# A change to a kernel

A Trainium2 kernel in raw Bass. Each change is traced through the code before it is run; then its result is given, and at the end why.

## The inputs

From the reference program:

~~~python
D_MODEL = 1024
BATCH = 1
SEQ = 256
DEPTH = 2
GRID_W = 64
CTX_LEN = 256
NA_HEAD_DIM = 64
NA_HEADS = (D_MODEL // 2) // NA_HEAD_DIM
NA_WIDTH = NA_HEADS * NA_HEAD_DIM
NA_KH = 8
NA_KW = 16
ML_HEAD_DIM = 128
ML_HEADS = (D_MODEL // 2) // ML_HEAD_DIM
ML_WIDTH = ML_HEADS * ML_HEAD_DIM
ML_CHUNK = 128
ML_GATE_CAP = 15.0
AB_IN_WIDTH = 3 * NA_WIDTH + 4 * ML_WIDTH + 4 * ML_HEADS
RW_HEAD_DIM = 64
RW_HEADS = D_MODEL // RW_HEAD_DIM
RW_DECAY_LORA = 64
RW_AAA_LORA = 64
RW_GATE_LORA = 160
RW_GN_EPS = 64e-5
D_FF = 4 * D_MODEL
ROPE_BASE = 10000.0
NORM_EPS = 1e-6
DEPTH_2 = 1
CHUNK = 64
CONV_K = 4
GDN_HEADS = D_MODEL // 128
GDN_DK = 128
GDN_DV = 128
GDN_QK = GDN_HEADS * GDN_DK
GDN_V = GDN_HEADS * GDN_DV
GDN_CONV_CH = 2 * GDN_QK + GDN_V
SSD_P = 64
SSD_HEADS = D_MODEL // SSD_P
SSD_G = 2
SSD_N = 128
SSD_INNER = SSD_HEADS * SSD_P
SSD_BC = SSD_G * SSD_N
SSD_CONV_CH = SSD_INNER + 2 * SSD_BC
MIX_WIDTH = GDN_V + SSD_INNER
N_EXPERTS = 32
TOP_K = 4
D_FF_2 = D_MODEL
def setup_inputs(seed=0):
    out = dict(first_inputs(seed))
    for name, value in second_inputs(seed + 1).items():
        if name != "x":
            out[name + "_2"] = value
    return out
def setup_inputs(seed=0):
    import zlib
    import numpy as np
    out = dict(_drawn_inputs(seed))
    spreads = {}
    factors = {'na_q_norm': 8.0,
     'na_k_norm': 8.0,
     'na_rpb': 8.0,
     'ml_head_norm': 3.933,
     'rw_w1': 8.0,
     'rw_w2': 8.0,
     'rw_a0': 3.806,
     'rw_lnx_w': 3.173,
     'rw_lnx_b': 6.42,
     'norm2_g_2': 3.041,
     'ssd_d_2': 8.0}
    for name, (base, spread) in spreads.items():
        noise = np.random.default_rng([zlib.crc32(name.encode()), seed]).standard_normal(out[name].shape)
        drawn = base * np.exp(spread * noise) if base else spread * noise
        out[name] = jnp.asarray(drawn.astype(out[name].dtype))
    for name, factor in factors.items():
        out[name] = (out[name] * factor).astype(out[name].dtype)
    return out
~~~

## The kernel

This version passes the check below. Parts that the changes do not touch are left out, as marked.

~~~python
import math
from contextlib import ExitStack
import numpy as np
import concourse.bass as bass
from concourse import mybir
F32 = mybir.dt.float32
U32 = mybir.dt.uint32
I32 = mybir.dt.int32
BF16 = mybir.dt.bfloat16
F32R = mybir.dt.float32r
ALU = mybir.AluOpType
ACT = mybir.ActivationFunctionType
# ... lines 13 to 38 left out
LEVELS = 7
# ... lines 40 to 63 left out
HALF_LEVELS = LEVELS - 1
N_SMALL = C2_LVL + 2 * HALF_LEVELS
def chunk_table():
# ... lines 67 to 69 left out
    for level in range(HALF_LEVELS):
# ... lines 71 to 134 left out
        self.plan, self.after = [], []
# ... lines 136 to 155 left out
    def take(self, pe):
        i = self.used
        pe.wait_ge(self.loaded[i % SLOTS], 16 * (i // SLOTS + 1))
        self.used += 1
        return self.view(i)
# ... lines 161 to 206 left out
    def take(self, pe, k):
        pe.wait_ge(self.s_low, k + 1)
        return self.parts(k)
# ... lines 210 to 229 left out
        banks = ph.ps("bank", [P, 8, 512])
# ... lines 231 to 513 left out
def turn(g, name, jobs, after=None):
# ... lines 515 to 562 left out
        banks = ph.ps("bank", [P, 8, 512])
# ... lines 564 to 770 left out
def attention(g, proj, qT, kT, catT, bm):
# ... lines 772 to 776 left out
    with Phase(g, "attn") as ph:
# ... lines 778 to 781 left out
        S = ph.ps("scores", [P, 3, 2, 512])
# ... lines 783 to 791 left out
        with nc.Block() as block:
            @block.vector
            def _(dve):
                ch = Chain(dve, own)
                v = nc.vector
                def top(u):
# ... lines 798 to 800 left out
                    if q < 2:
                        lat = S[:, u % 3, :, 256:512]
                        ch.link(v.tensor_tensor(lat, lat, bm[:, 2 * p:2 * p + 2, q, :], ALU.add))
# ... lines 804 to 1212 left out
        banks = ph.ps("bank", [P, BANKS, 512])
# ... lines 1214 to 1428 left out
def rw_chunks(g, scr, low_w, low_a, w2, a2, ctab, b16, pick, rows, y, coef, tables, s_stored):
    nc = g.nc
    M8 = KT
    with Phase(g, "rwkv") as ph:
# ... lines 1433 to 1449 left out
        s_sw, s_sa, s_pc, s_ei, s_at, s_ea = n("w"), n("a"), n("chunk_decay"), n("exp_in"), n("cum_before"), n("exp_a")
# ... lines 1451 to 1460 left out
        lat = lambda i: steps[i][1] >= 2
# ... lines 1462 to 1488 left out
        with nc.Block() as block:
            @block.sync
            def _(sync):
                for i, (d, t) in enumerate(steps):
                    if i:
                        sync.wait_ge(s_til, i)
                    for q, name in enumerate(("k", "kk", "r")):
                        if i == 0:
                            continue
                        if name == "r" and not lat(i):
# ... lines 1499 to 1505 left out
                    if i >= 2 and lat(i - 2):
                        sync.wait_ge(s_y0[1], sum(lat(j) for j in range(i - 1)))
# ... lines 1508 to 1512 left out
            def _(pool):
# ... lines 1514 to 1516 left out
                for i, (d, t) in enumerate(steps):
                    masks = [(m, l) for m in (RB, RK) for l in range(2)] if lat(i) else []
                    incl = small(C2_UP if d == 0 else C2_LO)
                    for k in range(1, HALF_LEVELS):
                        for l in range(2):
                            take(s_l[l] if k == 1 else s_t[l])
                            v.tensor_tensor(Lo[l][:, :, :], L[l][:, :, :],
                                            rep(small(C2_LVL + HALF_LEVELS * d + k), M8), ALU.mult).then_inc(s_lo[l], 1)
# ... lines 1525 to 1531 left out
            def _(pe):
# ... lines 1533 to 1567 left out
                def products(i):
                    A, B, K, R = range(4)
                    jobs = ((A, B, 0, s_pl), (K, A, 3, s_pm), (B, R, 1, s_prb), (K, R, 2, s_prk))
                    for lhs, rh, q, s in jobs[:4 if lat(i) else 2]:
# ... lines 1572 to 1577 left out
                def first_level(i, l):
                    take(s_x0[l])
                    take(s_l[l])
                    if lat(i):
# ... lines 1582 to 1602 left out
                def level_yx(k, l):
# ... lines 1604 to 1609 left out
                    if k < HALF_LEVELS - 1:
# ... lines 1611 to 1621 left out
                def solve(i, l):
                    take(s_yc[l])
                    for m in range(M8):
                        for c in range(2):
                            mm = nc.tensor.matmul(banks[l][cs(c), 0, m * CH:m * CH + CH], Y_of(HALF_LEVELS - 1, l, m)[cs(c), :],
                                                  lanes(at[i % 2][:, :])[cs(c), m, l, :], start=True, stop=True)
                    mm.then_inc(s_w[l], 1)
                    take(s_mvc[l])
                    for m in range(M8):
                        for c in range(2):
                            mm = nc.tensor.matmul(banks[l][cs(c), 2, m * CH:m * CH + CH], Y_of(HALF_LEVELS - 1, l, m)[cs(c), :],
                                                  L[l][cs(c), m, :], start=True, stop=True)
                    mm.then_inc(s_u[l], 1)
                def carry(i):
                    b, k, v = (lanes(x) for x in (bt[i % 2][:, :], kt_[i % 2][:, :], vs[i % 2]))
                    w = lanes(at[i % 2][:, :])
                    for l in range(2):
                        take(s_wc[l])
                    for m in range(M8):
                        for c, l in QUADS:
                            mm = nc.tensor.matmul(banks[c][cs(l), 1, m * CH:m * CH + CH], w[cs(c), m, l, :], b[cs(c), m, l, :],
                                                  start=True, stop=True)
                            if m == M8 - 1 and c != l:
                                mm.then_inc(s_pt[c], 1)
                    for m in range(M8):
                        for c, l in QUADS:
                            if m == 0 and c == l:
                                take(s_uc[l])
                            nc.tensor.matmul(banks[c][cs(l), 3, m * CH:m * CH + CH], b[cs(c), m, l, :], L[l][cs(c), m, :],
                                             start=(m == 0), stop=False, skip_group_check=True)
                    for m in range(M8):
                        for c, l in QUADS:
                            mm = nc.tensor.matmul(banks[c][cs(l), 3, m * CH:m * CH + CH], k[cs(c), m, l, :], v[cs(c), m, l, :],
                                                  start=False, stop=True, skip_group_check=True)
                            if m == M8 - 1 and c != l:
                                mm.then_inc(s_g[c], 1)
                def read(i):
                    w, v = lanes(at[i % 2][:, :]), lanes(vs[i % 2])
                    take(s_mask, 4)
                    for m in range(M8):
                        for c, l in QUADS:
                            mm = nc.tensor.matmul(banks[c][cs(l), 0, m * CH:m * CH + CH], w[cs(c), m, l, :], RB[l][cs(c), m, :],
                                                  start=True, stop=True)
                            if m == M8 - 1 and c != l:
                                mm.then_inc(s_qt[c], 1)
                    for l in range(2):
                        for m in range(M8):
                            for c in range(2):
                                nc.tensor.matmul(banks[l][cs(c), 2, m * CH:m * CH + CH], RB[l][cs(c), m, :],
                                                 L[l][cs(c), m, :], start=(m == 0), stop=False, skip_group_check=True)
                        for m in range(M8):
                            for c in range(2):
                                mm = nc.tensor.matmul(banks[l][cs(c), 2, m * CH:m * CH + CH], RK[l][cs(c), m, :],
                                                      v[cs(c), m, l, :], start=False, stop=False, skip_group_check=True)
                        mm.then_inc(s_y0[l], 1)
                def chunk(i, j):
                    c = order(i)[j]
                    s = st[(2 * i + j) % 3]
                    if not (j and last_of_dir(i)):
                        take(s_ptc[c])
                        if j:
                            take(s_s)
                        for m in range(M8):
                            for l in range(2):
                                mm = nc.tensor.matmul(banks[c][cs(l), 1, m * CH:m * CH + CH], X[c][cs(l), m, :], s[cs(l), m, :],
                                                      start=True, stop=True)
                        mm.then_inc(s_ch, 1)
                    else:
                        take(s_ptc[c])
                        take(s_s)
                    if lat(i):
                        take(s_qtc[c])
                        if not j:
                            for l in range(2):
                                take(s_y0[l])
                        for m in range(M8):
                            for l in range(2):
                                mm = nc.tensor.matmul(banks[l][cs(c), 2, m * CH:m * CH + CH], Lo[c][cs(l), m, :], s[cs(l), m, :],
                                                      start=False, stop=True, skip_group_check=True)
                                if j and m == M8 - 1:
                                    mm.then_inc(s_y[l], 1)
                tables["w2"].wait(pe)
                logits(0, 0)
                tables["a2"].wait(pe)
                logits(0, 1)
# ... lines 1707 to 1712 stand in the diff
                    if q >= 2:
                        turned(0, q - 2, q - 1)
                    turn_in(0, q)
                turned(0, nq - 2, nq)
                for i in range(N):
                    nxt = i + 1 < N
                    take(s_s)
                    products(i)
                    first_level(i, 0)
                    first_level(i, 1)
                    for l in range(2):
                        take(s_m[l])
                    if nxt:
                        logits(i + 1, 0)
                    for k in range(1, HALF_LEVELS):
                        level_t(k, 0)
                        level_t(k, 1)
                        if nxt and k == 1:
                            logits(i + 1, 1)
                        if nxt and k == 2:
# ... lines 1733 to 1744 stand in the diff
                    for l in range(2):
                        solve(i, l)
                    carry(i)
                    if lat(i):
                        read(i)
                    chunk(i, 0)
                    for c in range(2):
                        take(s_gc[c])
                    nq = (4 if lat(i + 1) else 3) if nxt else 0
                    if nxt:
                        take(s_til)
                        turn_in(i + 1, 0)
                    chunk(i, 1)
                    for q in range(1, nq):
                        if q >= 2:
                            turned(i + 1, q - 2, q - 1)
                        turn_in(i + 1, q)
                    if nxt:
                        turned(i + 1, nq - 2, nq)
                    if lat(i):
                        for l in range(2):
                            take(s_yo[l])
            @block.scalar
            def _(act):
                take = Take(act)
                exp_of = lambda q: tr[:, q, :, :].rearrange("p a b -> p (a b)")
                def sigmoid(i, which):
                    dst, s, done = ((at, s_wl, s_sw), (bt, s_al, s_sa))[which]
                    for j in range(2):
                        take(s)
                        nc.scalar.activation(dst[i % 2][:, j * 512:j * 512 + 512], banks[j][:, 3, :], ACT.Sigmoid).then_inc(done, 1)
                def decay(i):
                    take(s_tot)
                    nc.scalar.activation(pc[i % 2][:, :, :], banks[0][:, 3, 0:16].rearrange("p (a b) -> p a b", b=2),
                                         ACT.Exp, scale=-DECAY).then_inc(s_pc, 1)
                def exps(i):
                    for j in range(2):
                        take(s_cum)
                        sl = slice(j * 512, j * 512 + 512)
                        nc.scalar.activation(exp_of(1)[:, sl], banks[j][:, 3, :], ACT.Exp, scale=DECAY).then_inc(s_ei, 1)
                        if lat(i):
                            nc.scalar.activation(exp_of(2)[:, sl], banks[j][:, 3, :], ACT.Exp, scale=-DECAY).then_inc(s_ei, 1)
                def exp_a(i):
                    take(s_at)
                    nc.scalar.activation(exp_of(0), at[i % 2][:, :], ACT.Exp, scale=-DECAY).then_inc(s_ea, 1)
                def turned(i, first, last):
                    for q in range(first, last):
                        take(s_tr, 2)
                        nc.scalar.copy(tr[:, q, 4:8, :], banks[1][:, (3, 0)[q % 2], :].rearrange("p (a b) -> p a b", a=4))\
                            .then_inc(s_tra, 1)
                def copy(dst, src, ready, done):
                    take(ready)
                    nc.scalar.copy(dst, heads(src)).then_inc(done, 1)
                for name in ("w2", "a2", "masks"):
                    tables[name].issue(act)
                act.dma_start(ldk[:, K_, :], scr["k"][steps[0][1]]).then_inc(s_ldk, 16)
                act.dma_start(ldk[:, KK_, :], scr["kk"][steps[0][1]]).then_inc(s_ldk, 16)
                tables["ka"].issue(act)
                sigmoid(0, 0)
                act.dma_start(vs[0], scr["v"][steps[0][1]]).then_inc(s_ldv, 16)
                tables["rk"].issue(act)
                sigmoid(0, 1)
                decay(0)
                exps(0)
                exp_a(0)
                turned(0, 0, 4 if lat(0) else 3)
                for i in range(N):
                    nxt = i + 1 < N
                    if lat(i):
                        for l in range(2):
                            copy(RB[l][:, :, :], banks[l][:, 1, :], s_prb[l], s_rb[l])
                            copy(RK[l][:, :, :], banks[l][:, 2, :], s_prk[l], s_rk[l])
                    for l in range(2):
                        take(s_yr[l])
                        nc.scalar.copy(pair(X[l][:, :, :]), x_both(l)).then_inc(s_xc[l], 1)
                    if nxt:
                        sigmoid(i + 1, 0)
                    for k in range(1, HALF_LEVELS):
                        if nxt:
                            if k == 1:
                                sigmoid(i + 1, 1)
                            if k == 2:
# ... lines 1827 to 1833 stand in the diff
                            nc.scalar.copy(pair(Y[l][:, :, :]), banks[l][:, 1:3, 256:512]).then_inc(s_yc[l], 1)
                            if k < HALF_LEVELS - 1:
                                nc.scalar.copy(pair(X[l][:, :, :]), x_both(l)).then_inc(s_xc[l], 1)
                    for l in range(2):
                        copy(L[l][:, :, :], banks[l][:, 3, :], s_mv[l], s_mvc[l])
                    for l in range(2):
                        copy(lanes(at[i % 2][:, :])[:, :, l, :], banks[l][:, 0, :], s_w[l], s_wc[l])
                    for c in range(2):
                        copy(T[c][:, :, :], banks[c][:, 3, :], s_g[c], s_gc[c])
                    if nxt:
                        turned(i + 1, 0, 4 if lat(i + 1) else 3)
            @block.vector
            def _(dve):
                ch, take = Chain(dve, own), Take(dve)
                v = nc.vector
                def mix_k(i):
                    k = kt_[i % 2][:, :]
                    take(s_sa, 2)
                    take(s_ldk, 16 * (3 if lat(i) else 2))
                    if i == 0:
                        tables["ka"].wait(dve)
                        tables["masks"].wait(dve)
                    ch.link(v.scalar_tensor_tensor(out=k, in0=bt[i % 2][:, :], scalar=-1.0, in1=rows["ka"],
                                                   op0=ALU.add, op1=ALU.mult))
                    ch.link(v.scalar_tensor_tensor(out=k, in0=k, scalar=1.0, in1=ldk[:, K_, :],
                                                   op0=ALU.add, op1=ALU.mult))
                def mix_b(i):
                    ch.link(v.tensor_tensor(bt[i % 2][:, :], bt[i % 2][:, :], ldk[:, KK_, :], ALU.mult))
                def bonus_first(i):
                    ch.link(v.tensor_tensor(rt[:, :], ldk[:, R_, :], kt_[i % 2][:, :], ALU.mult))
                def bonus(i):
                    d, t = steps[i]
                    if i == 2:
                        tables["rk"].wait(dve)
                    ch.link(v.tensor_tensor(rt[:, :], rt[:, :], rows["rk"], ALU.mult))
                    ch.link(v.tensor_reduce(coef[:, d, t - 2, :], rt[:, :].rearrange("p (h d) -> p h d", h=RW_H), AX.X, ALU.add))
                def before(i):
                    for j in range(2):
                        take(s_ei, 2 if lat(i) else 1)
                        sl = slice(j * 512, j * 512 + 512)
                        ch.mark(v.tensor_tensor(at[i % 2][:, sl], banks[j][:, 3, :], at[i % 2][:, sl], ALU.subtract))
                    ch.wait()
                    v.sem_inc(s_at, 1)
                def scale(i):
                    e_a, e_i, e_r = (tr[:, q, :, :].rearrange("p a b -> p (a b)") for q in range(3))
                    a, b, k = at[i % 2][:, :], bt[i % 2][:, :], kt_[i % 2][:, :]
                    ch.mark(v.tensor_tensor(b, b, e_i, ALU.mult))
                    ch.mark(v.tensor_tensor(k, k, e_i, ALU.mult))
                    if lat(i):
                        ch.mark(v.tensor_tensor(rt[:, :], ldk[:, R_, :], e_r, ALU.mult))
                    take(s_ea)
                    ch.mark(v.scalar_tensor_tensor(out=a, in0=e_a, scalar=-1.0, in1=ldk[:, KK_, :], op0=ALU.mult, op1=ALU.mult))
                    ch.wait()
                    v.sem_inc(s_til, 1)
                def turned(i, first, last):
                    for q in range(first, last):
                        take(s_tr, 2)
                        v.tensor_copy(tr[:, q, 0:4, :], banks[0][:, (3, 0)[q % 2], :].rearrange("p (a b) -> p a b", a=4))\
                            .then_inc(s_trd, 1)
                def chain(i, j):
                    c = order(i)[j]
                    new = st[(2 * i + j + 1) % 3][:, :, :]
                    take(s_ch)
                    take(s_gc[c])
                    ch.link(v.tensor_tensor(new, heads(banks[c][:, 1, :]), T[c][:, :, :], ALU.add))
                    v.tensor_tensor(new, new, rep(pc[i % 2][:, :, c], CH, 2), ALU.mult).then_inc(s_s, 1)
                mix_k(0)
                mix_b(0)
                before(0)
                scale(0)
                turned(0, 0, 4 if lat(0) else 3)
                for i, (d, t) in enumerate(steps):
                    nxt = i + 1 < N
                    if i % 4 == 0:
                        v.memset(st[(2 * i) % 3][:, :, :], 0.0).then_inc(s_s, 1)
                    strict_lo, strict_up = (C2_LOS, C2_UPS) if d == 0 else (C2_UPS, C2_LOS)
                    level0 = small(C2_LVL + HALF_LEVELS * d)
                    for l in range(2):
                        take(s_pl[l])
                        ch.link(v.tensor_tensor(Lo[l][:, :, :], heads(banks[l][:, 0, :]), rep(level0, M8), ALU.mult))
# ... lines 1914 to 1921 left out
                    for l in range(2):
                        take(s_xc[l])
                        take.n[s_xc[l].name] += HALF_LEVELS - 2
                        v.tensor_copy(pair(Y[l][:, :, :]), banks[l][:, 1:3, 256:512]).then_inc(s_yc[l], 1)
                    for k in range(1, HALF_LEVELS):
# ... lines 1927 to 1931 left out
                        if nxt:
# ... lines 1933 to 1938 left out
                            if k == 4 and lat(i + 1):
                                bonus_first(i + 1)
                    if nxt and lat(i + 1):
# ... lines 1942 to 1951 left out
                    if lat(i):
# ... lines 1953 to 1963 left out
                    if lat(i):
# ... lines 1965 to 1972 left out
                    if nxt:
                        turned(i + 1, 1, 4 if lat(i + 1) else 3)
# ... lines 1975 to 2050 left out
        banks = ph.ps("bank", [P, 5, 512])
# ... lines 2052 to 2230 left out
def gd_chunks(g, feat, ktok, vtok, beta, ga, cums, og, table):
    nc = g.nc
    with Phase(g, "gdn") as ph:
# ... lines 2234 to 2246 left out
        levels = ph.sb("levels", [P, HALF_LEVELS, CH])
        masks = Fetch(g, "ldgdn", [(ident[:, :], table[:, C2_ID * CH:C2_ID * CH + CH]),
                                   (levels[:, :, :].rearrange("p k c -> p (k c)"),
                                    table[:, C2_LVL * CH:(C2_LVL + HALF_LEVELS) * CH])])
# ... lines 2251 to 2270 left out
        with nc.Block() as block:
# ... lines 2272 to 2276 left out
            def _(dve):
# ... lines 2278 to 2339 left out
                for k in range(HALF_LEVELS):
                    for i in range(2):
# ... lines 2342 to 2345 left out
                        else:
                            take(s_xc[i])
                            take.n[s_xc[i].name] += HALF_LEVELS - 1
                            v.tensor_copy(pair(Y[i][:, :, :]), banks[i][:, 0:2, 256:512]).then_inc(s_yc[i], 1)
                for i in range(2):
                    take(s_yc[i], HALF_LEVELS)
# ... lines 2352 to 2381 left out
            def _(pool):
# ... lines 2383 to 2403 left out
                for k in range(1, HALF_LEVELS):
# ... lines 2405 to 2408 left out
            def _(act):
# ... lines 2410 to 2431 left out
                for k in range(1, HALF_LEVELS):
# ... lines 2433 to 2454 left out
            def _(pe):
# ... lines 2456 to 2489 left out
                def level_yx(k, i):
# ... lines 2491 to 2502 left out
                    for m in range(M8):
                        for c in range(2):
                            mm = nc.tensor.matmul(banks[i][other(m, c), 2, m * CH:m * CH + CH], T_of(i, m)[other(m, c), :],
                                                  X[i][other(m, c), m, :], start=False, stop=(k == HALF_LEVELS - 1),
# ... lines 2507 to 2542 left out
                for k in range(1, HALF_LEVELS):
# ... lines 2544 to 2746 left out
        banks = ph.ps("bank", [P, 4, 512])
# ... lines 2748 to 3466 left out
def block2(g, a, out):
    nc = g.nc
    mod = lambda j, t: g.mods[0][:, 8 * j:8 * j + 8, 0]
    with ExitStack() as outer:
# ... lines 3471 to 3522 left out
        S = rounded_alias(nc, acc)
# ... lines 3524 to 3647 left out
~~~

## The check

Each version is built for the chip and then run in the instruction-level simulator with its race detector on. The run must end, and the outputs must be finite and agree with the reference within bounds. A version can fail by a data race, a semaphore race, a deadlock, NaN or inf, wrong values, a read of memory that it has not written, or a refusal by the build. The simulator fills memory that was never written with NaN and refuses most reads of bytes that still belong to an earlier tile. The race detector takes semaphore waits and drains, with what follows from them, as order. Queue order serves between TensorE's matmuls and transposes, except in the row-tile case below; on another engine it does not order a compute instruction's write after an earlier compute instruction's read, whatever the distance. It also counts as data races, when nothing orders them, two engines on one PSUM bank and 32-partition quadrant, reads included; two matmuls from different row tiles of one tiling mode into one bank and quadrant; and two Pool instructions in which different Q7 cores both read or both write the same 16 partitions, the cores being counted from each operand's start partition. A wait on an engine's compute instruction covers its earlier compute instructions. Most reads of SBUF or PSUM bytes last written under another tensor's name are refused, padding included.

## Change 1, to the kernel above

~~~diff
--- before.py
+++ after.py
@@ -1707,6 +1707,8 @@
                 tables["masks"].wait(pe)
                 totals(0)
                 cumulate(0)
+                take(s_at)
+                take(s_ei, 4 if lat(0) else 2)
                 take(s_til)
                 nq = 4 if lat(0) else 3
                 for q in range(nq):
@@ -1733,12 +1735,13 @@
                             totals(i + 1)
                         if nxt and k == 3:
                             cumulate(i + 1)
-                        if k == HALF_LEVELS - 1:
+                        if k == HALF_LEVELS - 2:
                             take(s_ldv, 16)
                             if nxt:
                                 take(s_at)
                                 take(s_ei, 4 if lat(i + 1) else 2)
                             mask_times_v(i, 0)
+                        if k == HALF_LEVELS - 1:
                             mask_times_v(i, 1)
                         level_yx(k, 0)
                         level_yx(k, 1)
@@ -1827,7 +1830,7 @@
                                 decay(i + 1)
                             if k == 3:
                                 exps(i + 1)
-                            if k == 4:
+                            if k == 5:
                                 exp_a(i + 1)
                         for l in range(2):
                             take(s_yr[l])
~~~

### Trace

1. Inventory of the hunks.
   - Hunk 1, PE prelude: adds `take(s_at)` and `take(s_ei, 4 if lat(0) else 2)` after `cumulate(0)`.
   - Hunk 2, PE level loop: with `LEVELS = 7` and `HALF_LEVELS = 6`, the takes of `s_ldv`, `s_at`, `s_ei` and `mask_times_v(i, 0)` move from k=5 to k=4. `mask_times_v(i, 1)` stays at k=5. The bank concerned is `banks[l][:, 3, :]`, which `copy(L[l]..., banks[l][:, 3, :], s_mv[l], ...)` later empties.
   - Hunk 3, ACT: `exp_a(i + 1)` moves from k=4 to k=5. It touches `tr[:, 0]`, `at[(i+1)%2]`, `s_at` and `s_ea`.

2. Prelude: can the new takes hang? `before(0)` ends in `v.sem_inc(s_at, 1)`. It needs `s_ei` from `exps(0)`, which needs `s_cum` from `cumulate(0)`, already issued on PE. `mix_k(0)` comes first on DVE and needs both sigmoids, whose logits precede on PE, plus loads and tables. The next PE line, `take(s_til)`, already waits for `scale(0)`, which follows `before(0)` on DVE. No cycle here.

3. Counts. `exps(i)` increments `s_ei` once per j, and once more per j if `lat(i)`: 4 or 2 per step. `s_at` rises by 1 per step. With the prelude takes, the loop at i=0 asks `s_at >= 2`, which is `before(1)`, and an `s_ei` sum over steps 0 and 1. At a middle i it asks i+2 and the sum through i+1. At i=N-1, `nxt` is false and nothing is taken, so the last request is N, equal to the number of increments. On the printed lines the earlier version's take at i=0 asked only for 1, already given by `before(0)`. A hidden take in `logits`, `totals` or `cumulate` would change this; those lines are left out.

4. Did the earlier version rest on ACT instead, and does hunk 3 remove that? There `exp_a(i+1)` at ACT k=4 waited for `s_at`, and ACT then made the k=4 X and Y copies that the next level uses. That would order PE at k=5 behind `before(i+1)`. With `exp_a` at k=5 this path is gone, but the corrected counts of step 3 wait directly on `before(i+1)` and `exps(i+1)`, so the path is not needed.

5. Bank 3 at k=4. The accesses for step i+1 are the logits, `totals`, and `cumulate` at k=3. Readers of the last are `exps(i+1)` (ACT, both j) and `before(i+1)` (DVE, both j). `s_ei` covers both ACT banks. `s_at` is incremented after `ch.wait()`, so it covers both DVE reads. Therefore `mask_times_v(i, 0)` on bank 0 at k=4 and `mask_times_v(i, 1)` on bank 1 at k=5 follow every printed reader. The second needs no wait of its own, since PE has already waited.

6. Can the earlier PE wait deadlock? At k=4, PE has issued `level_t(4, 0)`, `level_t(4, 1)` and `cumulate(i+1)`. ACT reaches `exps` at the head of its k=3, needing `s_cum` only beyond earlier levels. DVE must reach `before(i+1)`; its trip number is left out. If it sits at k<=4, the T copies ahead of it would need only `level_t(4)`, already issued. At k=5 the earlier version would apparently have stalled too: ACT k=4 waited on `s_at` before the copies feeding `level_t(5)`. Placement at k<=4 is thus indicated, though not printed.

7. `take(s_ldv, 16)` one level earlier: sync loads for step i wait on `s_til >= i`, that is `scale(i-1)`, which precedes step i; the other printed wait, on `s_y0[1]`, belongs to step i-2. Nothing printed there hangs on PE reaching k=5 of step i.

8. Inputs of the earlier product. The masked K·A operand is guarded by `take(s_m[l])` before the level loop, for both l. Its buffer is not printed. The result stays in bank 3 until ACT's L copy after the loop. That copy follows ACT's k=5 `take(s_yr[l])`, hence `level_yx(5)`, and with it the Pool's last reads of L for `Lo`. An earlier `s_mv[0]` cannot advance it.

9. `exp_a` at k=5: `scale(i+1)` takes `s_ea` before reading e_a and overwriting `a`. ACT at the head of k=5 needs only `s_at`. The call of `scale(i+1)` on DVE is left out; since `bonus_first` uses `rt` at k=4 and `bonus` must precede `scale`'s write of `rt`, it comes later. ACT reaches k=5 after `level_yx(4)`, which needs no `s_ea`. `tr[:, 0]` served `products(i)`, finished long before.

10. Weighing. No printed fault remains. The riskiest access is `mask_times_v(i, 0)` writing bank 3 of group 0 at k=4 against `before(i+1)`; `take(s_at)` closes it, made exact by the prelude take. The residual doubt is a hang from the unseen DVE trip or a hidden take. The forecast is a pass.

Verdict before the run: it passes the check (chance of passing: 86 in 100).

### Result

The version passed the check. It also gave the right result on a Trainium2 chip.

## Why change 1 passed

A near version failed with a data race:

~~~text
PsumBankConflict: PSUM bank conflict (core 0): PE WRITE(rwkv_psum_lane0) and the earlier DVE READ(rwkv_psum_lane0) both use PSUM bank 3, partitions 0-31, and nothing orders them: the earlier instruction is DVE instruction #986 and engine PE is only synchronized with DVE instructions through #985.
Prior Instruction I-17123 : DVE TensorTensor wait:S[rwkv_exp_in]>=3 out=[dt.float32@rwkv_A1_set:[[1024, 128], [1, 512]]] in=[dt.float32@rwkv_psum_lane0_set+1536:[[2048, 128], [1, 512]], dt.float32@rwkv_A1_set:[[1024, 128], [1, 512]]] op=AluOpType.subtract  update:S[rwkv_v_chain]++1
[cut]
~~~

From that version to this one:

~~~diff
--- before.py
+++ after.py
@@ -1708,4 +1708,6 @@
                 totals(0)
                 cumulate(0)
+                take(s_at)
+                take(s_ei, 4 if lat(0) else 2)
                 take(s_til)
                 nq = 4 if lat(0) else 3
~~~

The place most easily broken is `mask_times_v(i, 0)`, now at `k == HALF_LEVELS - 2`: it writes bank 3 of `banks[0]`, which `exps(i + 1)` and `before(i + 1)` read. The loop's `take(s_at)` and `take(s_ei, 4 if lat(i + 1) else 2)` ask for running totals. Step 0 already adds one to `s_at` and 2 or 4 to `s_ei`, so without the two prelude takes the loop at i=0 accepts `before(0)` and `exps(0)`: one step behind. With them it asks `s_at >= 2`, which `v.sem_inc(s_at, 1)` reaches only after `ch.wait()` in `before(1)`.

The near version lacked exactly those two lines. Its message shows a subtract into `rwkv_A1` from bank 3 of `rwkv_psum_lane0`, waiting for `rwkv_exp_in` >= 3. That fits `before(1)`, j=0, if neither step 0 nor step 1 is `lat`: `before(0)` then took 2 of `s_ei`, and `before(1)` asks for one more. PE was ordered only through #985, and the read is #986. The PE writer is likely `mask_times_v(0, 0)`; the message does not name its line.

The deciding rule is in the message and the Trainium skill's PSUM page: two engines on one bank and quadrant need an order. The kernel before the change had the same lagging count; there `exp_a(i + 1)` at k=4 likely held ACT's copies, and so PE at k=5, behind `before(i + 1)`. The near version on a chip: not run.

The trace in hindsight. Step 3 decided it: it recounted the takes and found that the old loop at i=0 asked only for 1, which `before(0)` gives, and that the prelude makes it 2. Step 4 named an ACT path that would order PE at k=5 behind `before(i + 1)`, and step 5 the bank 3 readers, of which the near message confirms the DVE one.



Step 6 rested on the unseen place of `before` in the DVE level loop, step 8 on unseen operands and increments, and step 9 on the unseen call of `scale`. The pass settles the open hang for the simulated run, and the chip run ended with the right result. Step 3's doubt about a hidden take of `s_at` or `s_ei` is also answered: the near race agrees with a count one step behind.

To carry over. When a PE write to a shared PSUM bank is moved earlier together with the semaphore take that guards it, recount that take's running total from the prelude on, since a total one step behind can be hidden by another engine's order at the old place.
